# A change to a kernel

A Trainium2 kernel in raw Bass. Each change is traced through the code before it is run; then its result is given, and at the end why.

## The inputs

From the reference program:

~~~python
D_MODEL = 1024
BATCH = 1
SEQ = 512
DEPTH = 2
GRID_W = 64
CTX_LEN = 256
MLA_HEADS = 8
MLA_NOPE = 64
MLA_ROPE = 32
MLA_QK = MLA_NOPE + MLA_ROPE
MLA_V = 64
MLA_Q_RANK = 768
MLA_KV_RANK = 256
MLA_WIDTH = MLA_HEADS * MLA_V
MLA_SCALE = 1.0 / math.sqrt(MLA_QK)
NA_HEADS = 4
NA_HEAD_DIM = 64
NA_WIDTH = NA_HEADS * NA_HEAD_DIM
NA_WIN_R = 8
NA_WIN_C = 16
NA_SCALE = 1.0 / math.sqrt(NA_HEAD_DIM)
POOL_WINDOWS = (2, 4, 8, 16)
POOL_GROUPS = 4
POOL_GROUP_DIM = 64
POOL_WIDTH = POOL_GROUPS * POOL_GROUP_DIM
MIX_WIDTH = MLA_WIDTH + NA_WIDTH + POOL_WIDTH
IN_COLS = MLA_Q_RANK + MLA_KV_RANK + MLA_ROPE + 3 * NA_WIDTH + POOL_WIDTH
D_FF = 2816
N_MOD = 9
ROPE_BASE = 10000.0
Q_BLOCK = 128
EPS = 1e-6
kernel_name = "hybrid_mla_natten_pool_macaron_dit"
_drawn_inputs = setup_inputs
def setup_inputs(seed: int = 0) -> dict:
    key = jax.random.key(seed)
    ks = jax.random.split(key, 24)
    f32 = jnp.float32
    L = DEPTH
    def nrm(k, shape, s):
        return jax.random.normal(k, shape, f32) * s
    return {
        "x": nrm(ks[0], (BATCH, SEQ, D_MODEL), 1.0),
        "c": nrm(ks[1], (BATCH, D_MODEL), 1.0),
        "ctx": nrm(ks[2], (BATCH, CTX_LEN, D_MODEL), 1.0),
        "c_ctx": nrm(ks[3], (D_MODEL,), 1.0),
        "w_mod": nrm(ks[4], (L, D_MODEL, N_MOD * D_MODEL), 0.5 * D_MODEL ** -0.5),
        "b_mod": nrm(ks[5], (L, N_MOD * D_MODEL), 0.02),
        "w_ffn_gate": nrm(ks[6], (L, 2, D_MODEL, D_FF), D_MODEL ** -0.5),
        "w_ffn_up": nrm(ks[7], (L, 2, D_MODEL, D_FF), D_MODEL ** -0.5),
        "w_ffn_down": nrm(ks[8], (L, 2, D_FF, D_MODEL), D_FF ** -0.5),
        "w_in": nrm(ks[9], (L, D_MODEL, IN_COLS), D_MODEL ** -0.5),
        "g_cq": 1.0 + nrm(ks[10], (L, MLA_Q_RANK), 0.05),
        "w_q_up": nrm(ks[11], (L, MLA_Q_RANK, MLA_HEADS * MLA_QK), MLA_Q_RANK ** -0.5),
        "g_ckv": 1.0 + nrm(ks[12], (L, MLA_KV_RANK), 0.05),
        "w_kv_up": nrm(ks[13], (L, MLA_KV_RANK, MLA_HEADS * (MLA_NOPE + MLA_V)), MLA_KV_RANK ** -0.5),
        "g_mla_q": 1.0 + nrm(ks[14], (L, MLA_QK), 0.05),
        "g_mla_k": 1.0 + nrm(ks[15], (L, MLA_QK), 0.05),
        "g_na_q": 1.0 + nrm(ks[16], (L, NA_HEAD_DIM), 0.05),
        "g_na_k": 1.0 + nrm(ks[17], (L, NA_HEAD_DIM), 0.05),
        "na_rpb": nrm(ks[18], (L, NA_HEADS, 2 * NA_WIN_R - 1, 2 * NA_WIN_C - 1), 0.1),
        "w_pool": nrm(ks[19], (L, POOL_GROUPS, POOL_GROUP_DIM, POOL_GROUP_DIM), POOL_GROUP_DIM ** -0.5),
        "pool_scale": 1.0 + nrm(ks[20], (L, POOL_WIDTH), 0.05),
        "w_out": nrm(ks[21], (L, MIX_WIDTH, D_MODEL), MIX_WIDTH ** -0.5),
    }
def setup_inputs(seed=0):
    import zlib
    import numpy as np
    out = dict(_drawn_inputs(seed))
    spreads = {}
    factors = {'ctx': 3.042,
     'g_cq': 8.0,
     'g_ckv': 8.0,
     'g_mla_q': 8.0,
     'g_mla_k': 8.0,
     'g_na_q': 8.0,
     'g_na_k': 8.0,
     'na_rpb': 25.055,
     'pool_scale': 5.949}
    for name, (base, spread) in spreads.items():
        noise = np.random.default_rng([zlib.crc32(name.encode()), seed]).standard_normal(out[name].shape)
        drawn = base * np.exp(spread * noise) if base else spread * noise
        out[name] = __import__('jax').numpy.asarray(drawn.astype(out[name].dtype))
    for name, factor in factors.items():
        out[name] = (out[name] * factor).astype(out[name].dtype)
    return out
~~~

## The kernel

This version passes the check below. Parts that the changes do not touch are left out, as marked.

~~~python
from contextlib import ExitStack
import numpy as np
import concourse.bass as bass
from concourse import mybir
F32 = mybir.dt.float32
F32R = mybir.dt.float32r
ALU = mybir.AluOpType
ACT = mybir.ActivationFunctionType
AX_X = mybir.AxisListType.X
P = 128
D_MODEL = 1024
KD = D_MODEL // P
SEQ, CTX = 512, 256
TOK = SEQ + CTX
# ... lines 15 to 18 left out
QK = NOPE + ROPE
Q_RANK, KV_RANK = 768, 256
MLA_SCALE = QK ** -0.5
NA_HEADS, NA_DIM, WIN_R, WIN_C = 4, 64, 8, 16
# ... lines 23 to 40 left out
STATS = 6
V_BMOD, V_GCQ, V_GCKV, V_PSC, V_GQ, V_GK, V_GNQ, V_GNK = 0, 72, 78, 80, 82, 83, 84, 85
PAD = 8
POOLW = PAD + CTX + PAD + SEQ + PAD
# ... lines 45 to 60 left out
UNITS = [units_of(l) for l in range(DEPTH)]
# ... lines 62 to 66 left out
PIECES = [("qn", KD, 2560, NA_WIDTH, c * P, P) for c in range(2)] + [("kn", KD, 0, NA_WIDTH, c * P, P) for c in range(2)] + \
# ... lines 68 to 71 left out
T_P = len(MIX_TILES)
T_WO = T_P + len(PIECES)
PIECE_OF = {"qn": (0, 2, 2560, NA_WIDTH, NA_WIDTH, KD), "kn": (2, 4, 0, NA_WIDTH, NA_WIDTH, KD),
            "vn": (4, 7, 2304, VN_PITCH, VN_PITCH, KD), "q0": (7, 9, 0, HALF_Q, HALF_Q, KQ),
# ... lines 76 to 78 left out
REGION_AFTER = {2: ("ckv", 1), 4: "qn", 7: "kn", 9: "vn", 11: "q0"}
# ... lines 80 to 82 left out
N_START = SEQ // P + CTX // P + 2
_o = N_START
for _l in range(DEPTH):
    for _fi in range(2):
# ... lines 87 to 90 left out
        if _fi == 0:
# ... lines 92 to 94 left out
            WIDTHS += [chunks * m for _, chunks, _, _, _, m in PIECES] + [KD * P] * KD
# ... lines 96 to 133 left out
def last_pair(inst, half):
    return max((v0 + b - 1 for _, b, _, v0 in FF_SEGS[inst][half] if v0 is not None), default=None)
FF_EXTRA = [[19, 31], [None] * 2, [None] * 2, [None] * 2]
def program(nc, x, c, ctx_in, c_ctx, w_mod, w_mod_rows, b_mod, w_gate, w_up, w_down, w_in, g_cq, w_q_up, g_ckv, w_kv_up,
            g_mla_q, g_mla_k, g_na_q, g_na_k, na_rpb, w_pool, pool_scale, w_out,
            k_ident, k_cos, k_sin, k_invcnt, out):
    with ExitStack() as ctx:
        def sem(name):
            return ctx.enter_context(nc.semaphore(name))
        base = (nc.sbuf_base + 63) // 64 * 64
        place = {}
        def sb(name, shape, dt, at=None, off=0):
            nonlocal base
            size = int(np.prod(shape[1:])) * 4
            if at is None:
                start, base = base, base + (size + 31) // 32 * 32
            else:
                start = place[at][0] + off
                assert off + size <= place[at][1] + 0, (name, off, size, place[at])
            place[name] = (start, size)
            return nc.alloc_sbuf_tensor_at(name, shape, dt, offset=start)
# ... lines 155 to 202 left out
        y_f = sb("y_f", [P, 6, TOK], F32, "harea", KD * TOK * 4)
# ... lines 204 to 223 left out
        na_hi = sb("na_hi", [P, 2, BIAS_COLS], F32R, "wring", 13 * TOK * 4)
        mod_raw = sb("mod_raw", [P, 2, D_MODEL], F32)
        cs_rows = sb("cs_rows", [P, 2, D_MODEL], F32)
        yp_f = sb("yp_f", [P, 2, TOK], F32, "mod_raw", 0)
        cos_t = sb("cos_t", [P, SEQ // P, ROPE], F32)
        sin_t = sb("sin_t", [P, SEQ // P, ROPE], F32)
        gain_r = sb("gain_r", [P, DEPTH, 2, ROPE], F32)
        turn = sb("turn", [P, 2, 2, SEQ // P, ROPE], F32, "mod_raw", 2 * TOK * 4)
        kr_t = sb("kr_t", [P, TOK // P, ROPE], F32)
        kr_n = sb("kr_n", [P, TOK // P, ROPE], F32)
# ... lines 234 to 240 stand in the diff
        eps = sb("eps", [P, 1], F32)
        mod_first = sb("mod_first", [P, KD, START_MOD * P], F32, "sarea", 0)
        mod_rows = sb("mod_rows", [P, START_MOD // MOD_GROUP, MOD_GROUP * P], F32, "harea", KD * TOK * 4)
        crows = sb("crows", [P, P], F32, "scratch", 3 * TOK * 4)
        vrows = sb("vrows", [P, DEPTH, P], F32, "sarea", START_MOD * KD * P * 4)
        vecs = sb("vecs", [P, DEPTH, P], F32)
        vecs_half = sb("vecs_half", [P, DEPTH, P], F32)
        cs = sb("cs", [P, KD, 2], F32)
        mod = sb("mod", [P, DEPTH * MOD_TILES, 2], F32)
        mv = sb("mv", [P, 3, KD, 2], F32)
        pair = [ctx.enter_context(nc.psum_tensor(f"pair{i}", [P, 1024], F32)) for i in range(2)]
        pmid = ctx.enter_context(nc.psum_tensor("pmid", [P, 1024], F32))
        psum2 = ctx.enter_context(nc.psum_tensor("psum2", [P, 1024], F32))
        mod_row_ps = [x[0:2, a:a + MOD_GROUP * P] for x in (pmid, psum2) for a in (0, 512)]
# ... lines 255 to 269 left out
        n_sq, n_acc, n_sum, n_std, n_rstd = (sem(f"n_{k}") for k in ("sq", "acc", "sum", "std", "rstd"))
# ... lines 271 to 280 left out
        c_sq, c_added, c_hi, c_sum, c_read, c_root = (sem(f"c_{k}") for k in ("sq", "added", "hi", "sum", "read", "root"))
        u_sq, u_sum, u_std, u_rec, u_t = (sem(f"u_{k}") for k in ("sq", "sum", "std", "rec", "t"))
        k_summed, k_refined, v_done, v_free = sem("k_summed"), sem("k_refined"), sem("v_done"), sem("v_free")
        kr_out, kr_sq, kr_sum, kr_turn = (sem(f"kr_{k}") for k in ("out", "sq", "sum", "turn"))
# ... lines 285 to 288 left out
        a_s, a_max, a_exp, a_rsum, a_copied, a_t, a_pth, a_ptl, a_pv, a_out = (
            sem(f"a_{k}") for k in ("s", "max", "exp", "rsum", "copied", "t", "pth", "ptl", "pv", "out"))
        a_added, na_stacked = sem("a_added"), sem("na_stacked")
# ... lines 292 to 301 left out
        def split_hi(eng, t, w, done, raw=w_raw):
# ... lines 303 to 308 left out
        def split_lo(eng, t, w, raw=w_raw):
# ... lines 310 to 316 left out
        def product(eng, t, o, chunks, lhs, rhs, cols, at=lambda a: a):
            products(eng, [(t, o, lhs)], chunks, rhs, cols, None, at)
        def products(eng, outs, chunks, rhs, cols, before_chunk=None, at=lambda a: a):
# ... lines 320 to 363 left out
        def pool_chunks(n):
            return sum(1 for i in range(n) if on_pool(i))
# ... lines 366 to 377 left out
        def tail_square(eng, q, e, o):
            j, p = e % 2, e // 2
            a, b, _ = norm_parts(q)[p]
# ... lines 381 to 390 left out
        def norm_add(eng, q, k):
# ... lines 392 to 394 left out
            eng.tensor_tensor(acc[:, 0:w], acc[:, 0:w], sq[:, k.odd, 0:w], ALU.add).then_inc(n_acc, 1)
        def tail_add(eng, q, e):
            a, b, _ = norm_parts(q)[e // 2]
            eng.wait_ge(n_sq, squares_at(q) + KD - 2 + e + 1)
            eng.wait_ge(n_acc, adds_at(q) + KD - 2 + e + 1)
            eng.tensor_tensor(acc[:, a:b], acc[:, a:b], sq[:, e % 2, a:b], ALU.add).then_inc(n_acc, 1)
        def tail_residual(eng, q, e, o):
# ... lines 402 to 408 left out
            eng.scalar_tensor_tensor(x, pair[o.odd][:, a:b], mv[:, 2, KD - 2 + j, m:m + 1], x, ALU.mult, ALU.add)\
               .then_inc(acc_free[o.odd] if p else tail_read, 1)
        SUM_AT = TOK
        def norm_tokens(q, p):
            a, b, _ = norm_parts(q)[p]
            return range(a // P, b // P)
        def norm_sum(eng, q, p):
# ... lines 416 to 418 left out
            for tc in norm_tokens(q, p):
                last = eng.matmul(psum2[:, SUM_AT + tc:SUM_AT + tc + 1], acc[:, tc * P:(tc + 1) * P], ones[:, 0:1],
                                  start=True, stop=True)
            last.then_inc(n_sum, 1)
        def norm_std(eng, q, p):
            t = norm_tokens(q, p)
            eng.wait_ge(n_sum, sums_at(q) + (p + 1 if norms[q]["tail"] else 2))
            eng.activation(nstat[:, 0, t.start:t.stop], psum2[:, SUM_AT + t.start:SUM_AT + t.stop], ACT.Sqrt, bias=eps[:, 0:1],
                           scale=1.0 / D_MODEL).then_inc(n_std, 1)
        def norm_rstd(eng, q, p):
            t = norm_tokens(q, p)
            eng.wait_ge(n_std, sums_at(q) + p + 1)
            eng.reciprocal(nstat[:, 1, t.start:t.stop], nstat[:, 0, t.start:t.stop]).then_inc(n_rstd, 1)
        def norm_spread(eng, q, p):
# ... lines 433 to 435 left out
            for tc in norm_tokens(q, p):
                last = eng.transpose(psum2[:, tc * P:(tc + 1) * P], nstat[:, 1, tc:tc + 1].broadcast_to([P, P]), ident[:, :])
# ... lines 438 to 443 left out
        def norm_scale(eng, q, p, k):
# ... lines 445 to 452 left out
            eng.scalar_tensor_tensor(t, xT[:, k, a:b], mv[:, 0, k, m:m + 1], psum2[:, a:b], ALU.mult, ALU.mult)\
# ... lines 454 to 460 left out
        def norm_lo(eng, q, p, k):
# ... lines 462 to 465 left out
            eng.scalar_tensor_tensor(h_lo[:, k, a:b], t, mv[:, 1, k, m:m + 1], h_hi[:, k, a:b].bitcast(F32),
                                     ALU.add, ALU.subtract).then_inc(n_lo, 1)
# ... lines 468 to 471 left out
        def part_products(eng, o, chunks, lhs, rhs, a, b, before=None, done=None):
# ... lines 473 to 484 left out
        def tail_pe(eng, q, tiles, chunks, rhs):
# ... lines 486 to 491 left out
            for p, (a, b, _) in enumerate(norm_parts(q)):
# ... lines 493 to 502 left out
        def open_pe(eng, q, tiles, cols):
# ... lines 504 to 509 left out
            (a, b, _), (a2, b2, _) = norm_parts(q)
# ... lines 511 to 541 left out
        def open_act(eng, q, tiles=None, rest=True):
# ... lines 543 to 565 left out
        def open_dve(eng, q, tiles=None, rest=True):
# ... lines 567 to 598 left out
        def open_pool(eng, q, tiles):
            (t6, o6), _ = tiles
# ... lines 601 to 628 left out
        def mod_vectors(eng, l, b):
            mod_ready(eng, l * MOD_TILES + (3 * b + 2) * KD)
            for which, group, add in ((0, 3 * b + 1, 1.0), (1, 3 * b, 0.0)):
                u = l * MOD_TILES + group * KD
                for j in range(2):
                    eng.scalar_tensor_tensor(mv[:, which, :, j], mod[:, u:u + KD, j], add,
                                             vecs[:, l, V_BMOD + group * KD:V_BMOD + (group + 1) * KD],
                                             ALU.add, ALU.add).then_inc(mv_ready, 1)
        def gate_vectors(eng, l, b):
# ... lines 638 to 640 left out
            for j in range(2):
                eng.scalar_tensor_tensor(mv[:, 2, :, j], mod[:, u:u + KD, j], 1.0 if b == 1 else 0.5,
                                         bias[:, l, V_BMOD + group * KD:V_BMOD + (group + 1) * KD],
                                         ALU.mult, ALU.add).then_inc(gate_ready, 1)
# ... lines 645 to 652 left out
        def mod_turn(eng):
            eng.wait_ge(mod_row_act, START_MOD // MOD_GROUP // 2)
            eng.wait_ge(mod_row_dve, START_MOD // MOD_GROUP // 2)
            for u in range(START_MOD):
                row = mod_rows[0:2, u // MOD_GROUP, u % MOD_GROUP * P:(u % MOD_GROUP + 1) * P]
                last = eng.transpose(pmid[:, 2 * u:2 * u + 2], row, ident[0:2, 0:2])
# ... lines 659 to 668 left out
        def cs_spread_out(eng, j):
# ... lines 670 to 672 left out
            for k in range(KD):
                last = eng.transpose(pmid[:, k * P:(k + 1) * P], cs[:, k, j:j + 1].broadcast_to([P, P]), ident[:, :])
# ... lines 675 to 678 left out
        def mod_dot(eng, v, a):
# ... lines 680 to 682 left out
            for j in range(2):
                if not (v.stride == 0 and v.const == PAIR_0 and a + j == 0):
                    eng.wait_ge(mod_step, v.n(-PAIR_0) * PAIR_STEPS + (2 * a + j))
                eng.scalar_tensor_tensor(pmid[:, 0:D_MODEL], mod_raw[:, a, :], 1.0, cs_rows[:, j, :], ALU.mult, ALU.mult,
# ... lines 687 to 700 left out
        def ff_pe(eng, inst):
            cols, at = (PARTS[:1], lambda a: a) if inst == 3 else (EVEN, even_at)
            for half in range(2):
                n0, o0 = FF_T0[inst] + 30 * half, FF_O0[inst] + 30 * half
                for a, b, _, v0 in FF_SEGS[inst][half]:
# ... lines 706 to 734 left out
        def out_turn(eng, d):
# ... lines 736 to 739 left out
            for g in range(SEQ // P):
                last = eng.transpose(BANKS[d % 4][:, g * P:(g + 1) * P], xT[:, d, g * P:(g + 1) * P], ident[:, :])
# ... lines 742 to 746 left out
        def out_store(eng, i, rows):
# ... lines 748 to 750 left out
            for r in rows:
# ... lines 752 to 796 left out
        def ff_act(eng, inst):
            w = ff_cols(inst)[-1][1]
            eng.preload_act_table_set("silu_and_others")
            for half in range(2):
                n0, o0 = FF_T0[inst] + 30 * half, FF_O0[inst] + 30 * half
                s0 = (2 * inst + half) * HALF
                for a, b, _, _ in FF_SEGS[inst][half]:
# ... lines 804 to 835 left out
        def residual(eng, o, d, cols):
            eng.wait_ge(acc_done, o.n(1))
            for a, b, p, at in cols:
                last = eng.scalar_tensor_tensor(
                    xT[:, bass.ds(d, 1), a:b].rearrange("p a t -> p (a t)"), pair[o.odd][:, at:at + b - a],
                    mv[:, 2, bass.ds(d, 1), p], xT[:, bass.ds(d, 1), a:b].rearrange("p a t -> p (a t)"),
                    ALU.mult, ALU.add)
            last.then_inc(acc_free[o.odd], 1)
        def ff_dve(eng, inst):
# ... lines 845 to 847 left out
            for half in range(2):
                n0, o0 = FF_T0[inst] + 30 * half, FF_O0[inst] + 30 * half
                s0 = (2 * inst + half) * HALF
                for a, b, _, v0 in FF_SEGS[inst][half]:
                    for i in steps(eng, a, b):
# ... lines 853 to 864 left out
                        eng.tensor_tensor(into, up, gate, ALU.mult).then_inc(acc_free[(o + 1).odd], 1)
# ... lines 866 to 893 left out
        def mo(l, kind, c=0):
            return Nth(0, 1, MIX_O0[l] + (MIX_FEATURES + len(UNITS[l]) if kind == "wo" else MIX_OUT[kind, c]))
        def tile_at(n):
            return sum(1 for kind, _ in MIX_ORDER[0:n] if kind != "wpool")
# ... lines 898 to 911 left out
        for l in range(DEPTH):
            dve_n, act_n = EV_DVE[-1], EV_ACT[-1]
            for kind, g, t in UNITS[l]:
# ... lines 915 to 917 left out
                for _ in range(TURNS[kind]):
# ... lines 919 to 927 left out
            Q_UNITS.append(Q_UNITS[-1] + sum(1 for unit in UNITS[l] if unit[0] == "q"))
        BANKS = [pmid[:, 0:512], pmid[:, 512:1024], psum2[:, 0:512], psum2[:, 512:1024]]
# ... lines 930 to 936 left out
        def latent_product(eng, t, dst, a, d):
            _, _, off, pitch, n, chunks = PIECE_OF["kv"]
# ... lines 939 to 963 left out
        def value_lo(eng, l, t):
            eng.wait_ge(v_hi_done, TOK // P * l + t + 1)
            eng.scalar_tensor_tensor(token_values(1, t), value_heads(l, t), c_stat[:, 3, t:t + 1],
                                     token_values(0, t).bitcast(F32), ALU.mult, ALU.subtract).then_inc(v_free, 1)
        def unit_product(eng, l, u):
            kind, g, t = UNITS[l][u]
            o = uo(l, u)
            _, p_end, off, pitch, n, chunks = PIECE_OF[unit_key(UNITS[l][u])]
# ... lines 972 to 986 left out
        def unit_turn(eng, l, u):
# ... lines 988 to 1002 left out
            for b in range(TURNS[kind]):
# ... lines 1004 to 1010 left out
                for m, src in enumerate(blocks[4 * b:4 * b + 4]):
                    last = eng.transpose(turn_bank(l, u, b)[0:src.shape[-1], m * P:(m + 1) * P], src, ident[:, :])
# ... lines 1013 to 1018 left out
        def mix_pe(eng, l):
            t0 = MIX_T0[l]
            open_pe(eng, X_NORM[l, 1], [(Nth(0, 1, t0 + n), mix_outs(l, n)[0]) for n in range(2)], len(q_cols(l)))
            for n, (kind, c) in enumerate(MIX_ORDER):
# ... lines 1023 to 1041 left out
                if (kind, c) == ("ckv", 0):
                    latent_sum(eng, l, acc_q, q_width(l), psum2[:, 0:6], 5)
            n = len(UNITS[l])
            for s in range(n + 2):
                if s < n:
                    unit_product(eng, l, s)
                if s == 0:
                    latent_sum(eng, l, acc_k, TOK, psum2[:, 512:518], 6)
# ... lines 1050 to 1072 left out
        def mix_tile_load(eng, l, n):
            t = Nth(0, 1, MIX_T0[l] + n)
            if n >= T_P:
                kind, chunks, _, _, c0, m = PIECES[n - T_P]
# ... lines 1077 to 1080 left out
                if kind == "q":
                    i = n - T_P - PIECE_OF["q0"][0]
                    src = w_q_up[l].rearrange("(k p) n -> p k n", p=P)[:, :, i * m:(i + 1) * m]
                else:
                    col = {"qn": C_QN, "kn": C_KN, "vn": C_VN, "kr": C_KR - NA_WIDTH}[kind] + c0
# ... lines 1086 to 1105 left out
        def wo_load(eng, l, t, raw=w_raw):
# ... lines 1107 to 1109 left out
        def mix_sp(eng, l):
# ... lines 1111 to 1120 left out
            nb = att_chunks(l)
# ... lines 1122 to 1135 left out
            eng.wait_ge(a_out, (ATT_C0[l] + 6 * nb) // 2)
# ... lines 1137 to 1139 left out
        def piece_views(l, p):
            _, chunks, off, pitch, c0, m = PIECES[p]
            t = Nth(0, 1, MIX_T0[l] + T_P + p)
            hi, lo = (x[:, off:off + chunks * pitch].rearrange("p (k m) -> p k m", k=chunks)[:, :, c0:c0 + m]
                      for x in (reg_hi, reg_lo))
            return t, w_raw[:, t.odd, 0:chunks * m].rearrange("p (k m) -> p k m", k=chunks), hi, lo
        def piece_hi(eng, l, p):
            t, raw, hi, _ = piece_views(l, p)
# ... lines 1148 to 1176 left out
        def pool_parts(l):
            return ((0, SEQ, 2 * PAD + CTX), (SEQ, TOK, PAD))[:len(q_cols(l))]
# ... lines 1179 to 1189 left out
        def mix_act(eng, l):
            t0 = MIX_T0[l]
            for n, (kind, c) in enumerate(MIX_ORDER):
# ... lines 1193 to 1199 left out
                if kind in ("cq", "ckv"):
                    o = outs[0]
                    i, added, w, acc_x, hi, _, gain = latent(l, kind, c)
# ... lines 1203 to 1270 left out
            eng.wait_ge(a_out, y_done(l, 5))
# ... lines 1272 to 1280 left out
        def mix_dve(eng, l):
            t0 = MIX_T0[l]
            eng.wait_ge(gain_scaled, 4)
            for n, (kind, c) in enumerate(MIX_ORDER):
# ... lines 1285 to 1292 left out
                if kind == "pool":
# ... lines 1294 to 1296 left out
                    if q_width(l) == TOK:
                        eng.tensor_copy(pu[:, PAD:PAD + CTX], pair[o.odd][:, SEQ:TOK])
                    eng.tensor_copy(pu[:, 2 * PAD + CTX:2 * PAD + CTX + SEQ].rearrange("p (r g c) -> p g r c", r=ROWS, c=COLS),
                                    pair[o.odd][:, 0:SEQ].rearrange("p (g r c) -> p g r c", r=ROWS, c=COLS))\
                       .then_inc(acc_free[o.odd], 1)
                elif kind == "wpool":
                    eng.wait_ge(wp_done, 2 * l + c + 1)
                    eng.tensor_scalar(yp_f[:, c, 0:q_width(l)], pmid[:, 0:q_width(l)], vecs[:, l, V_PSC + c:V_PSC + c + 1],
                                      None, ALU.mult).then_inc(wp_read, 1)
                else:
# ... lines 1307 to 1309 left out
                    eng.scalar_tensor_tensor(lo[:, c, 0:w], pair[o.odd][:, 0:w], gain, hi[:, c, 0:w].bitcast(F32),
                                             ALU.mult, ALU.subtract).then_inc(acc_free[o.odd], 1)
# ... lines 1312 to 1320 left out
                if kind in ("cq", "ckv") and c:
# ... lines 1322 to 1324 left out
                    eng.tensor_tensor(acc_x[:, 0:w], acc_x[:, 0:w], sq[:, added % 2, 0:w], ALU.add).then_inc(c_added, 1)
            m = q_tiles(l)
            eng.wait_ge(c_sum, 2 * l + 1)
            eng.tensor_scalar(c_stat[:, 0, 0:m], psum2[:, 0:m], EPS / Q_RANK, EPS * EPS, ALU.mult, ALU.add)\
               .then_inc(c_read, 1)
            units = UNITS[l]
            for s in range(len(units) + 2):
                if s < len(units):
# ... lines 1333 to 1336 left out
                    else:
                        heads = 8 if kind == "k" else 4
                        eng.wait_ge(u_sq, nu + 1)
                        eng.tensor_reduce(u_stat[:, nu % 2, 0, 0:heads], unit_squares(kind, nu), AX_X, ALU.add)\
                           .then_inc(k_summed if kind == "k" else u_sum, 1)
                        if kind == "k":
                            eng.wait_ge(k_summed, TOK // P * l + t + 1)
                            eng.wait_ge(c_read, C_READS * l + 5)
                            eng.tensor_scalar(u_stat[:, nu % 2, 0, :], u_stat[:, nu % 2, 0, :], c_stat[:, 6, t:t + 1], None,
                                              ALU.add).then_inc(u_sum, 1)
                if s >= 2 and units[s - 2][0] in ("qn", "kn"):
                    kind_e, _, t_e = units[s - 2]
                    at, gain = (0, V_GNQ) if kind_e == "qn" else (2, V_GNK)
                    eng.wait_ge(u_t, TURN_AT[l][s - 2] + 1)
                    eng.tensor_scalar(na_f[:, at:at + 2, t_e * P:(t_e + 1) * P],
                                      turn_bank(l, s - 2)[:, 0:2 * P].rearrange("p (h t) -> p h t", h=2),
                                      vecs[:, l, gain:gain + 1], None, ALU.mult).then_inc(ev_dve, 1)
                if s == 2:
                    eng.wait_ge(c_sum, 2 * (l + 1))
                    eng.tensor_scalar(c_stat[:, 1, 0:6], psum2[:, 512:518], 1.0 / KV_RANK, EPS, ALU.mult, ALU.add)\
                       .then_inc(c_read, 1)
                if s == 3:
                    eng.wait_ge(c_root, l + 1)
                    eng.reciprocal(c_stat[:, 3, 0:6], c_stat[:, 2, 0:6]).then_inc(c_read, 1)
                if s < len(units) and units[s] == ("q", 0, 0):
                    eng.wait_ge(kr_sq, l + 1)
                    eng.tensor_reduce(c_stat[:, 4, 0:6], kr_n[:, :, :], AX_X, ALU.add).then_inc(kr_sum, 1)
                    eng.wait_ge(kr_sum, l + 1)
                    eng.tensor_scalar(c_stat[:, 5, 0:6], c_stat[:, 4, 0:6], QK * EPS, None, ALU.add).then_inc(c_read, 1)
                    eng.wait_ge(c_read, C_READS * l + 4)
                    eng.tensor_tensor(c_stat[:, 6, 0:6], c_stat[:, 5, 0:6], c_stat[:, 1, 0:6], ALU.mult).then_inc(c_read, 1)
                if s < len(units) and kind != "vn":
                    rec = u_stat[:, nu % 2, 2, 0:heads]
                    spread = lambda d: rec.unsqueeze(2).broadcast_to([P, heads, d])
                    eng.wait_ge(u_std, nu + 1)
                    eng.reciprocal(rec, u_stat[:, nu % 2, 1, 0:heads]).then_inc(u_rec, 1)
                    eng.wait_ge(u_rec, nu + 1)
                    if kind == "k":
                        done = 3 * (TOK // P * l + t)
                        tmp = u_stat[:, nu % 2, 3, :]
                        eng.scalar_tensor_tensor(tmp, rec, -0.5 / QK, rec, ALU.mult, ALU.mult).then_inc(k_refined, 1)
                        eng.wait_ge(k_refined, done + 1)
                        eng.tensor_tensor(tmp, tmp, u_stat[:, nu % 2, 0, :], ALU.mult).then_inc(k_refined, 1)
                        eng.wait_ge(k_refined, done + 2)
                        eng.scalar_tensor_tensor(rec, tmp, 1.5, rec, ALU.add, ALU.mult).then_inc(k_refined, 1)
# ... lines 1382 to 1385 left out
                    if kind in ("qn", "kn"):
                        eng.tensor_tensor(na_st[:, i % 3, :].rearrange("p (h d) -> p h d", d=NA_DIM), unit_heads(kind, o),
                                          spread(NA_DIM), ALU.mult).then_inc(acc_free[o.odd], 1)
                    elif kind == "q":
                        eng.tensor_tensor(q_st[:, i % 3, :].rearrange("p (h d) -> p h d", d=QK), unit_heads(kind, o),
                                          spread(QK), ALU.mult).then_inc(acc_free[o.odd], 1)
                    else:
                        st = k_st[:, t % 3, :].rearrange("p (h d) -> p h d", d=QK)
                        eng.tensor_tensor(st[:, :, 0:NOPE], unit_heads(kind, o), spread(NOPE), ALU.mult)\
                           .then_inc(acc_free[o.odd], 1)
                        eng.wait_ge(kr_turn, l + 1)
                        eng.tensor_tensor(st[:, :, NOPE:], kr_n[:, t, :].unsqueeze(1).broadcast_to([P, heads, ROPE]),
                                          spread(ROPE), ALU.mult).then_inc(k_staged, 1)
# ... lines 1399 to 1420 left out
        def turned_halves(eng, dst, src, table, h, part):
            view = lambda x: x.rearrange("p t (a h d) -> p t a h d", a=2, h=2)
            eng.tensor_tensor(view(dst)[:, :, :, h, :], view(src)[:, :, :, 1 - h, :], table(h), ALU.mult).then_inc(part, 1)
        def turn_tables(eng, l):
            eng.wait_ge(table_loaded, 16 * (2 + 2 * DEPTH))
            eng.wait_ge(mod_step, mod_pairs_before(l) * PAIR_STEPS)
            for which in range(2):
                gain = gain_r[:, l, which, :]
                eng.tensor_tensor(turn[:, which, 0, :, :], cos_t[:, :, :], gain.unsqueeze(1).broadcast_to([P, SEQ // P, ROPE]),
                                  ALU.mult).then_inc(turn_ready, 1)
                for h in range(2):
                    view = lambda x: x.rearrange("p t (a h d) -> p t a h d", a=2, h=2)[:, :, :, h, :]
                    swapped = gain.rearrange("p (a h d) -> p a h d", a=2, h=2)[:, :, 1 - h, :]
                    eng.tensor_tensor(view(turn[:, which, 1, :, :]), view(sin_t[:, :, :]),
                                      swapped.unsqueeze(1).broadcast_to([P, SEQ // P, 2, ROPE // 4]), ALU.mult)\
                       .then_inc(turn_ready, 1)
            eng.wait_ge(turn_ready, 6 * (l + 1))
        def turn_keys(eng, l):
# ... lines 1439 to 1441 left out
            eng.tensor_tensor(kr_n[:, 0:n, :], kr_t[:, 0:n, :], turn[:, 1, 0, :, :], ALU.mult).then_inc(q_part, 1)
            for h in range(2):
                turned_halves(eng, kr_tmp[:, :, :], kr_t[:, 0:n, :], halves, h, q_part)
            eng.tensor_tensor(kr_n[:, n:, :], kr_t[:, n:, :],
                              gain_r[:, l, 1, :].unsqueeze(1).broadcast_to([P, CTX // P, ROPE]), ALU.mult).then_inc(q_part, 1)
            eng.wait_ge(q_part, part + 4)
            eng.tensor_tensor(kr_n[:, 0:n, :], kr_n[:, 0:n, :], kr_tmp[:, :, :], ALU.add).then_inc(q_part, 1)
            eng.wait_ge(q_part, part + 5)
            eng.wait_ge(c_root, l + 1)
            eng.tensor_tensor(kr_n[:, :, :], kr_n[:, :, :], c_stat[:, 2, 0:6].unsqueeze(2).broadcast_to([P, TOK // P, ROPE]),
                              ALU.mult).then_inc(kr_turn, 1)
        def turn_queries(eng, l):
            heads, part, first = MLA_HEADS // 2, PARTS_TURNED[l] + 5, first_unit(l, "q")
            for u, (kind, g, t) in enumerate(UNITS[l]):
# ... lines 1456 to 1460 left out
                if t * P >= SEQ:
                    eng.tensor_tensor(src, src, gain_r[:, l, 0, :].unsqueeze(1).broadcast_to([P, heads, ROPE]), ALU.mult)\
# ... lines 1463 to 1467 left out
                eng.tensor_tensor(direct, src, turn[:, 0, 0, t, :].unsqueeze(1).broadcast_to([P, heads, ROPE]), ALU.mult)\
                   .then_inc(q_part, 1)
                table = turn[:, 0, 1, t, :].rearrange("p (a h d) -> p a h d", a=2, h=2)
                for h in range(2):
                    turned_halves(eng, crossed, src,
                                  lambda h: table[:, :, h, :].unsqueeze(1).broadcast_to([P, heads, 2, ROPE // 4]), h, q_part)
                part += 3
                eng.wait_ge(q_part, part)
                eng.tensor_tensor(src, direct, crossed, ALU.add).then_inc(q_turned, 1)
        def mix_pool(eng, l):
            done = pool_steps(l, 0)
            for c in range(2):
# ... lines 1480 to 1484 left out
                for at in (0, PAD + CTX, 2 * PAD + CTX + SEQ):
# ... lines 1486 to 1489 left out
                begin = 0 if q_width(l) == TOK else PAD + CTX
                src, cur, lo, hi = pu, 0, begin, POOLW
                for reach in ((1, 1) if c == 0 else (1, 1, 2, 4)):
                    back, ahead = (1, 0) if src is pu else (reach, reach)
                    lo, hi = lo + back, hi - ahead
                    eng.tensor_tensor(ps[cur][:, lo:hi], src[:, lo - back:hi - back], src[:, lo + ahead:hi + ahead],
                                      ALU.add).then_inc(pool_step, 1)
# ... lines 1497 to 1505 left out
                for g in range(2):
                    r = slice(g * 64, g * 64 + 64)
                    eng.tensor_tensor(ps[0][r, a:b], ps[g][r, a:b], inv_cnt[r, a:b], ALU.mult).then_inc(pool_step, 1)
# ... lines 1509 to 1516 left out
        def att_chunks(l):
            return 12 if l < DEPTH - 1 else 8
        ATT_C0 = [0, 6 * 12]
        ATT_SPLITS = 26
        def chunk_info(l, c):
            pair_n, c = divmod(c, att_chunks(l))
            per = att_chunks(l) // 2
            j, q0 = c // per, (c % per) * P
            kind, i = ("mla", pair_n) if pair_n < 4 else ("na", pair_n - 4)
            return kind, i, j, q0, (((SEQ - P * near(kind, q0)[1], SEQ), PARTS[1]) if q0 < SEQ else PARTS[1:])
        def near(kind, q0):
            if q0 >= SEQ:
                return 0, 0
            first, end = NEAR[q0 // P] if kind == "na" else (0, SEQ // P)
            return first, end - first
# ... lines 1532 to 1537 stand in the diff
            kind, i, j, q0, _ = chunk_info(l, c)
            return (2 * i + j if kind == "mla" else MLA_HEADS + 2 * i + j), q0 == 0
        def group_first(l, g):
            per = att_chunks(l) // 2
            return g * per
        GROUPS = MLA_HEADS + NA_HEADS
        def na_rows(g):
            j = (g - MLA_HEADS) % 2
            return slice(j * NA_DIM, (j + 1) * NA_DIM), slice((1 - j) * NA_DIM, (2 - j) * NA_DIM)
        def splits(g, w=TOK):
            qh, ql, kh, kl = att_set[g % 2]
# ... lines 1549 to 1565 left out
        def biased(l, c):
            kind, _, _, q0, _ = chunk_info(l, c)
            return kind == "na" and q0 < SEQ
        def bias_tables(l, c):
            kind, i, j, _, _ = chunk_info(l, c)
            return 4 * l + 2 * i + j + 1
        def bias_at(l, s):
            nb = att_chunks(l)
            per = nb // 2
            return {nb + 3: (0, 0), 2 * nb + 3: (0, 1), 4 * nb + per + 2: (1, 0), 5 * nb + 2: (1, 1)}.get(s)
        def latent_parts(l, c):
            return sum(1 for layer in range(l + 1) for x in range(c if layer == l else n_chunks(layer))
                       if chunk_info(layer, x)[3] < SEQ)
        Y_ORDER = [0, 1, 6, 7, 2, 3, 4, 5]
        def y_split_at(l, s):
            (pair_n, at), per = divmod(s, att_chunks(l)), att_chunks(l) // 2
            return {(1, 7): [0], (2, 7): [1], (3, per + 1): [6], (3, per + 2): [7], (3, per + 3): [2],
                    (4, 7): [3], (5, 7): [4]}.get((pair_n, at), [])
        def y_done(l, k):
            return (ATT_C0[l] + (k + 1) * att_chunks(l)) // 2
        def y_src(k, w):
            return y_f[:, k, 0:w] if k < 6 else yp_f[:, k - 6, 0:w]
# ... lines 1588 to 1593 left out
        def attention_pe(eng, l):
            c0, n = ATT_C0[l], n_chunks(l)
# ... lines 1596 to 1600 left out
            for s in range(n + 4):
                if s == 2:
                    eng.wait_ge(v_free, TOK // P * (l + 1))
                if s < n:
                    kind, i, j, q0, keys = chunk_info(l, s)
                    g, new = att_group(l, s)
                    qh, ql, kh, kl = att_set[g % 2]
                    rows = slice(0, QK) if kind == "mla" else slice(0, 2 * NA_DIM)
# ... lines 1609 to 1612 left out
                    wait_if(eng, a_exp, c0 + s - 1)
                    for a, b in keys:
                        dst, q, d = pair[s % 2][:, a:b], slice(q0, q0 + P), moved(kind, q0, a)
                        eng.matmul(dst, qh[rows, q], kh[rows, a + d:b + d], start=True, stop=False)
                        if kind == "mla":
                            eng.matmul(dst, qh[rows, q], kl[rows, a:b], start=False, stop=False)
                        last = eng.matmul(dst, ql[rows, q], kh[rows, a + d:b + d], start=False,
                                          stop=not (biased(l, s) and a < SEQ))
                    if biased(l, s):
                        first, a = BIAS_FIRST[q0 // P], keys[0][0]
# ... lines 1623 to 1627 left out
                if 2 <= s < n + 2:
                    c = s - 2
                    keys = chunk_info(l, c)[4]
                    eng.wait_ge(a_exp, c0 + c + 1)
                    for a, b in keys:
# ... lines 1633 to 1635 left out
                        else:
                            wait_if(eng, a_ptl, c0 + c)
                        for k in range(a // P, b // P):
                            last = eng.transpose(pmid[:, k * P:(k + 1) * P], prob[:, c % 3, k * P:(k + 1) * P], ident[:, :])
                        last.then_inc((a_latent_t, a_t)[part], 1)
                if s >= 4:
                    b, part = (s - 4) // 2, s % 2
                    kind, i, j, q0, keys = chunk_info(l, 2 * b)
                    tiles = [[k for k in range(TOK // P) if k >= SEQ // P or 0 <= k - near(kind, x)[0] < near(kind, x)[1]]
                             for x in (q0, q0 + P)]
                    kc = sorted(set(tiles[0] + tiles[1]), key=lambda k: (k >= SEQ // P, not all(k in t for t in tiles), k))
# ... lines 1647 to 1657 stand in the diff
                        c1, c2 = [h for h in range(2) if k in tiles[h]][0], [h for h in range(2) if k in tiles[h]][-1] + 1
                        dst, slots = both[:, c1:c2, :], slice(2 * (b % 2) + c1, 2 * (b % 2) + c2)
                        ph, pl = pt_hi[:, k, slots, :], pt_lo[:, k, slots, :]
                        first, end = k == kc[0], k == kc[-1]
                        if first:
                            eng.matmul(dst, vals[:, k, :], ph, start=True, stop=False)
                        last = eng.matmul(dst[0:V_DIM], vals[:, k, 0:V_DIM], pl, start=False, stop=False)
                        if not first:
                            last = eng.matmul(dst, vals[:, k, :], ph, start=False, stop=end)
                    if part:
                        last.then_inc(a_pv, 1)
        def attention_split_hi(eng, l, g, which=slice(None)):
            for src, hi, lo in splits(g, q_width(l))[1][which]:
                eng.activation(hi, src, ACT.Copy).then_inc(a_hi, 1)
        def attention_act(eng, l):
            c0, n = ATT_C0[l], n_chunks(l)
            eng.wait_ge(ev_dve, EV_DVE[l + 1])
            for s in range(n + 5):
                for k in y_split_at(l, s):
                    if k < 6:
                        eng.wait_ge(a_out, y_done(l, k))
                    y_hi(eng, l, k)
                if 2 <= s < n + 2:
                    c = s - 2
                    if c >= 4:
                        eng.wait_ge(a_pv, c0 // 2 + (c - 4) // 2 + 1)
                    kind, _, _, q0, keys = chunk_info(l, c)
                    for a, b in keys:
                        d = moved(kind, q0, a)
                        if a < SEQ:
                            eng.wait_ge(a_latent_t, latent_parts(l, c) + 1)
                        else:
                            eng.wait_ge(a_t, c0 + c + 1)
# ... lines 1691 to 1693 left out
                if s >= 5 and s % 2 and s < n + 4:
                    b = (s - 5) // 2
                    kind, i, j, q0, _ = chunk_info(l, 2 * b)
                    r, other, bank = slice(j * 64, j * 64 + 64), slice(64 - j * 64, 128 - j * 64), (b % 2) * 512
                    eng.wait_ge(a_pv, c0 // 2 + b + 1)
                    eng.activation(y_f[r, i if kind == "mla" else 4 + i, q0:q0 + 2 * P], psum2[other, bank:bank + 2 * P],
                                   ACT.Copy).then_inc(a_copied, 1)
                if s < n:
                    kind, i, j, q0, keys = chunk_info(l, s)
                    a, b = keys[0][0], TOK
                    eng.wait_ge(a_max, c0 + s + 1)
                    wait_if(eng, a_t, c0 + s - 2)
                    eng.activation(prob[:, s % 3, a:b], pair[s % 2][:, a:b], ACT.Exp, bias=stat[:, s % STATS, 0:1], accum_out=stat[:, s % STATS, 1:2]).then_inc(a_exp, 1)
# ... lines 1707 to 1714 left out
                for delay in range(3):
                    g, new = att_group(l, s - delay) if 0 <= s - delay < n else (0, False)
                    if new and g + 1 < GROUPS:
                        if delay == 0:
                            eng.wait_ge(a_s, c0 + s)
# ... lines 1720 to 1743 left out
        def attention_dve(eng, l):
            c0, n = ATT_C0[l], n_chunks(l)
# ... lines 1746 to 1748 left out
            for t in VALUES_AT[1]:
                value_lo(eng, l, t)
            for s in range(n + 5):
                if s < n:
                    a, b = chunk_info(l, s)[4][0][0], TOK
                    eng.wait_ge(a_s, c0 + s + 1)
                    eng.tensor_reduce(stat[:, s % STATS, 0:1], pair[s % 2][:, a:b], AX_X, ALU.max, negate=True).then_inc(a_max, 1)
                if s >= 6 and s % 2 == 0:
                    b = (s - 6) // 2
                    kind, i, j, q0, _ = chunk_info(l, 2 * b)
# ... lines 1759 to 1767 stand in the diff
                    for a, b in keys:
                        d = moved(kind, q0, a)
                        if a < SEQ:
                            eng.wait_ge(a_latent_hi, latent_parts(l, c) + 1)
                        else:
                            eng.wait_ge(a_pth, c0 + c + 1)
                        eng.tensor_tensor(pt_lo[:, (a + d) // P:(b + d) // P, c % 4, :],
                                          pmid[:, a:b].rearrange("p (k q) -> p k q", q=P),
                                          pt_hi[:, (a + d) // P:(b + d) // P, c % 4, :].bitcast(F32), ALU.subtract)\
                           .then_inc(a_latent_lo if a < SEQ else a_ptl, 1)
                if n + 1 <= s < n + 3:
                    t = Nth(0, 1, MIX_T0[l] + T_WO + s - n - 1)
                    eng.wait_ge(w_hi_done, t.n(1))
                    eng.tensor_tensor(wo_lo[:, s - n - 1, :], wo_first[:, t.odd, :], wo_hi[:, s - n - 1, :].bitcast(F32),
                                      ALU.subtract).then_inc(w_lo_done, 1)
                if 1 <= s <= n and s % 2 == 0:
                    c = s - 1
                    eng.wait_ge(a_exp, c0 + c + 1)
# ... lines 1786 to 1792 stand in the diff
            cols = slice(n * MOD_GROUP * P, (n + 1) * MOD_GROUP * P)
            for h in range(2):
                k = slice(h * KD // 2, (h + 1) * KD // 2)
                eng.dma_start(mod_first[:, k, cols], w_mod[0].rearrange("(k p) m -> p k m", p=P)[:, k, cols])\
                   .then_inc(mod_first_loaded[n][h], 16)
        @block.sync
        def _(sp):
            sp.dma_start(crows[0:KD, :], c.rearrange("a (k p) -> (a k) p", p=P)).then_inc(c_loaded, 16)
            sp.dma_start(crows[KD:2 * KD, :], c_ctx.rearrange("(k p) -> k p", p=P)).then_inc(c_loaded, 16)
            sp.dma_start(ident[:, :], k_ident).then_inc(const_loaded, 16)
# ... lines 1803 to 1826 left out
        def _(pool):
# ... lines 1828 to 1848 left out
        def _(pe):
            pe.wait_ge(const_loaded, 16)
            pe.wait_ge(c_loaded, 32)
            pe.transpose(psum2[:, 512:512 + 2 * KD], crows[0:2 * KD, :], ident[0:2 * KD, 0:2 * KD]).then_inc(c_turned, 1)
            pe.wait_ge(cs_ready, 2)
            mod_product(pe, MOD_ORDER[0])
            for o in range(TOK // P):
# ... lines 1856 to 1858 left out
                for k in range(KD):
                    last = pe.transpose(pair[o % 2][:, k * P:(k + 1) * P], x_rows[:, o, k * P:(k + 1) * P], ident[:, :])
# ... lines 1861 to 1865 left out
            for l in range(DEPTH):
                o = TOK // P + l
                pe.wait_ge(acc_free[o % 2], o // 2)
                pe.transpose(pair[o % 2][:, 0:P], vrows[:, l, :], ident[:, :]).then_inc(acc_done, 1)
# ... lines 1870 to 1880 left out
        def _(act):
# ... lines 1882 to 1884 left out
            act.activation(ident_r[:, :], ident[:, :], ACT.Copy).then_inc(ident_ready, 1)
            act.wait_ge(c_turned, 1)
            for j in range(2):
                act.activation(cs[:, :, j], psum2[:, 512 + j * KD:512 + (j + 1) * KD], ACT.Silu).then_inc(cs_ready, 1)
# ... lines 1889 to 1910 left out
        def _(dve):
# ... lines 1912 to 1930 left out
            dve.tensor_scalar(vecs_half[:, :, :], vecs[:, :, :], 0.5, None, ALU.mult).then_inc(vec_half_ready, 1)
            dve.wait_ge(vec_half_ready, 1)
            for col, scale in ((V_GQ, MLA_SCALE), (V_GNQ, NA_SCALE)):
                gains = vecs[:, :, col:col + 1].rearrange("p l a -> p (l a)")
                dve.tensor_scalar(gains, gains, scale, None, ALU.mult).then_inc(gain_scaled, 1)
# ... lines 1936 to 1957 left out
def constants():
    ident = np.eye(P, dtype=np.float32)
# ... lines 1960 to 1970 left out
    for g in range(POOL_G):
        w = 2 << g
        for start, n in ((PAD, CTX), (2 * PAD + CTX, SEQ)):
# ... lines 1974 to 1976 left out
    return dict(k_ident=ident, k_cos=cos, k_sin=sin, k_invcnt=inv)
# ... lines 1978 to 1981 left out
        first, end = NEAR[group]
# ... lines 1983 to 2004 left out
~~~

## The check

Each version is built for the chip and then run in the instruction-level simulator with its race detector on. The run must end, and the outputs must be finite and agree with the reference within bounds. A version can fail by a data race, a semaphore race, a deadlock, NaN or inf, wrong values, a read of memory that it has not written, or a refusal by the build. The simulator fills memory that was never written with NaN and refuses most reads of bytes that still belong to an earlier tile. The race detector takes semaphore waits and drains, with what follows from them, as order. Queue order serves between TensorE's matmuls and transposes, except in the row-tile case below; on another engine it does not order a compute instruction's write after an earlier compute instruction's read, whatever the distance. It also counts as data races, when nothing orders them, two engines on one PSUM bank and 32-partition quadrant, reads included; two matmuls from different row tiles of one tiling mode into one bank and quadrant; and two Pool instructions in which different Q7 cores both read or both write the same 16 partitions, the cores being counted from each operand's start partition. A wait on an engine's compute instruction covers its earlier compute instructions. Most reads of SBUF or PSUM bytes last written under another tensor's name are refused, padding included.

## Change 1, to the kernel above

~~~diff
--- before.py
+++ after.py
@@ -234,7 +234,8 @@
         kr_tmp = sb("kr_tmp", [P, SEQ // P, ROPE], F32)
         u_stat = sb("u_stat", [P, 2, 4, MLA_HEADS], F32)
         c_stat = sb("c_stat", [P, 7, 8], F32)
-        stat = sb("stat", [P, STATS, 3], F32)
+        stat = sb("stat", [P, STATS, 2], F32)
+        heads_rec = sb("heads_rec", [P, 2, SEQ // P + CTX // P, 2], F32)
         nstat = sb("nstat", [P, 2, TOK // P], F32)
         ident = sb("ident", [P, P], F32)
         ones = sb("ones", [P, P], F32)
@@ -1532,6 +1533,10 @@
         def moved(kind, q0, a):
             first, n = near(kind, q0)
             return first * P - (SEQ - n * P) if a < SEQ else 0
+        def pair_at(l, c):
+            return c // att_chunks(l)
+        def second_heads(l, b):
+            return sum(chunk_info(l, 2 * x)[2] for x in range(b))
         def n_chunks(l):
             return 6 * att_chunks(l)
         def att_group(l, c):
@@ -1647,11 +1652,13 @@
                     if part == 0:
                         eng.wait_ge(a_ptl, c0 + 2 * b + 2)
                         wait_if(eng, a_out, c0 // 2 + b - 1)
-                        eng.wait_ge(a_rsum, c0 + 2 * b + 2)
-                        for h in range(2):
-                            at = (b % 2) * 512 + (2 + h) * P
-                            eng.transpose(psum2[:, at:at + P], stat[:, (2 * b + h) % STATS, 2:3].broadcast_to([P, P]),
-                                          ident[:, :])
+                        if j:
+                            eng.wait_ge(a_rsum, c0 + 2 * b + 2)
+                            for h in range(2):
+                                at = (b % 2) * 512 + (2 + h) * P
+                                both_heads = heads_rec[:, pair_at(l, 2 * b) % 2, q0 // P + h, :]
+                                eng.transpose(psum2[:, at:at + P], both_heads.unsqueeze(2).broadcast_to([P, 2, P // 2]),
+                                              ident[:, :])
                     vals = v_both[:, :, 2 * i + j, :] if kind == "mla" else vn_both[i][:, :, j, :]
                     both = psum2[:, (b % 2) * 512:(b % 2) * 512 + 2 * P].rearrange("p (c q) -> p c q", c=2)
                     for k in kc[:len(kc) // 2] if part == 0 else kc[len(kc) // 2:]:
@@ -1759,9 +1766,13 @@
                     r, bank = slice(j * 64, j * 64 + 64), (b % 2) * 512
                     y = y_f[r, i if kind == "mla" else 4 + i, q0:q0 + 2 * P]
                     eng.wait_ge(a_copied, c0 // 2 + b + 1)
-                    eng.tensor_tensor(y, y, psum2[r, bank:bank + 2 * P], ALU.add).then_inc(a_added, 1)
-                    eng.wait_ge(a_added, c0 // 2 + b + 1)
-                    eng.tensor_tensor(y, y, psum2[r, bank + 2 * P:bank + 4 * P], ALU.mult).then_inc(a_out, 1)
+                    if j == 0:
+                        eng.tensor_tensor(y, y, psum2[r, bank:bank + 2 * P], ALU.add).then_inc(a_out, 1)
+                    else:
+                        eng.tensor_tensor(y, y, psum2[r, bank:bank + 2 * P], ALU.add).then_inc(a_added, 1)
+                        eng.wait_ge(a_added, c0 // 4 + second_heads(l, b) + 1)
+                        y = y_f[:, i if kind == "mla" else 4 + i, q0:q0 + 2 * P]
+                        eng.tensor_tensor(y, y, psum2[:, bank + 2 * P:bank + 4 * P], ALU.mult).then_inc(a_out, 1)
                 if 2 <= s < n + 2:
                     c = s - 2
                     kind, _, _, q0, keys = chunk_info(l, c)
@@ -1786,7 +1797,9 @@
                     if c >= STATS:
                         eng.wait_ge(a_pv, c0 // 2 + (c - STATS) // 2 + 1)
                     two = slice((c - 1) % STATS, (c - 1) % STATS + 2)
-                    eng.reciprocal(stat[:, two, 2:3], stat[:, two, 1:2]).then_inc(a_rsum, 2)
+                    _, _, j, q0, _ = chunk_info(l, c - 1)
+                    eng.reciprocal(heads_rec[:, pair_at(l, c) % 2, q0 // P:q0 // P + 2, j:j + 1], stat[:, two, 1:2])\
+                       .then_inc(a_rsum, 2)
         blocks = ["ff0", "mix0", "ff1", "ff2", "mix1", "ff3"]
         block = ctx.enter_context(nc.Block())
         def first_mod_load(eng, n):
~~~

### Trace

1. The diff, in order.
- Allocation: `stat` goes from [P, 6, 3] to [P, 6, 2]. `heads_rec` [P, 2, 6, 2] is new.
- Helpers: `pair_at` (c over chunks per pair) and `second_heads` (count of earlier b with j = 1).
- PE: the wait on `a_rsum` and both transposes now run only for j = 1. They read both heads from `heads_rec` and write psum2 columns bank+256 to bank+511.
- DVE output: j = 0 only adds and increments `a_out`. j = 1 adds (`a_added`), waits, and multiplies all 128 rows (`a_out`).
- DVE reciprocal: the destination moves from `stat` column 2 to `heads_rec[:, pair%2, q0//P.., j]`.

2. Space. `sb` rounds to 32 bytes. `stat` was 72, so 96; it is now 48, so 64. `heads_rec` is 2·6·2·4 = 96 bytes. The growth is 64 bytes per partition, too small for a sum. Neither tensor uses `at`, so neither overlays anything.

3. Indices of the reciprocal. In layer 0 `att_chunks` is 12 and per is 6. For c = 1, chunk_info(0) gives j 0, q0 0: slots 0:2. For c = 5, chunk 4 has q0 512: slots 4:6, the last of six. For c = 7, chunk 6 has j 1, q0 0. For c = 71, chunk 70 gives pair 5, j 1, q0 512, slot half 1. In layer 1 per is 4 and q0 reaches 256 on even chunks. `two` starts at 0, 2 or 4 and stays inside 6. Source and destination are both [P, 2, 1]. Chunks c-1 and c lie in one pair since 12 and 8 are even.

4. Is every value written before the transposes read it? PE at j = 1 waits `a_rsum, c0 + 2 * b + 2`. For layer 0, b = 3: 8 means chunks 0 to 7 are done, at `.then_inc(a_rsum, 2)` each. The transposes for h = 0, 1 read slots q0//P + h with q0 = 0: column 0 from chunks 0, 1 and column 1 from chunks 6, 7. The wait covers both. For b = 5 the slots are 4 and 5, from chunks 4, 5, 10, 11, and the wait is for 12. In layer 1, b = 2: 72 + 6 = 78, chunks 0 to 5; the read needs 0, 1 and 4, 5. Closed.

5. Can a reciprocal overwrite `heads_rec` while PE still reads it? The same half returns two pairs later. Pair 2, c = 25 waits `a_pv` at (25-6)//2 + 1 = 10, so b = 9 is finished; pair 0's last transposes belong to b = 5. Across layers, layer 1's c = 1 has no `a_pv` wait of its own since c < STATS. Half 0 was last read for pair 4 at b = 29, and DVE at layer 0's c = 71 waited for (65)//2 + 1 = 33. Half 1, last read at b = 35 of layer 0, is rewritten at layer 1 c = 9, which waits 36 + 1 + 1 = 38. Closed by `eng.wait_ge(a_pv, c0 // 2 + (c - STATS) // 2 + 1)`.

6. What rested on the removed `a_rsum` wait for j = 0? PE still waits `a_ptl, c0 + 2 * b + 2`, produced by DVE at its step 2b+3. The reciprocal of chunks 2b, 2b+1 stands at DVE step 2b+2, earlier. A wait covers an engine's earlier instructions, so the old order remains. For `stat` column 1, ACT's exp at s writes slot s%6 after `a_max, c0 + s + 1`. That max stands after the reciprocal of chunk s-6, whose step is at most s-4. Column 0 is rewritten by DVE after `a_s`, which follows PE's wait `a_exp, c0 + s - 1`; the old bias read was at s-6. Closed.

7. Layout of the transpose. `both_heads` is [P, 2]; with the broadcast [P, 2, 64] free position m holds head m//64. The Trainium skill (TensorE page) gives `out = in.T @ identity`, so output row m is head m//64's reciprocal over 128 queries. Rows 0:64 get head 0 and 64:128 head 1, matching `r = slice(j * 64, j * 64 + 64)`. The operand has partition dim 0 and free steps 1 and 0, a legal pattern with 128 elements against an output of 128 partitions. The only unproved matter is whether the builder takes a three-dimensional `in_`; the printed lines show three-dimensional TensorE inputs only for matmul's moving side.

8. Accumulation bits. For j = 1 the transposes come first, then `start=True` on the value matmul. The PSUM page says first_mm clears bits over the bank and not data, so columns 256:512 survive. The later matmuls write only columns 0:256. For j = 0 columns 256:512 hold older data and nobody reads them: that branch has only the add.

9. DVE multiplication at j = 1 reads y rows 0:64 as well. Layer 0, b = 3: ACT copied rows 0:64 for q0 = 0 at b = 0 and DVE added them at b = 0. The in-place multiply needs both adds complete. It waits `a_added, c0 // 4 + second_heads(l, b) + 1` = 0 + 0 + 1, the increment from the add just before. That wait covers the earlier DVE add too, which closes read-after-write and write-after-read on one queue. The DVE page warns that its drain alone would not.

10. `a_added` counts. Layer 0 has 36 b, of which 18 have j = 1: b = 3, 4, 5, 9 and so on; b = 9 waits 4, b = 35 waits 18. Layer 1 has c0//4 = 18 and pattern 0, 0, 1, 1: b = 2 waits 19, b = 3 waits 20, b = 23 waits 30. Each equals the increments issued by then; DVE is the only incrementer, and no deadlock appears.

11. `a_out` still rises once per b on either branch. The PE bank reuse waits b-1, meaning b-2 is complete, and both users have the bank b%2. At layer 1, b = 0 waits 35, so b = 34 in bank 0 is finished. For j = 0, the add is DVE's last read of the bank. `y_done(0, 0)` = 6 covers the multiply of b = 5, so `y_hi` gets normalised rows of both heads; no printed reader takes one half of a pair early.

12. PSUM conflict from the wider multiply? It touches all quadrants of bank b%2. ACT's copy of that bank is before it by `a_copied`, ACT's next visit needs `a_pv` of b+2, and PE's next writes need `a_out` of b. In SBUF, ACT's following copies go to another q0 or another i. Only one multiply input is in PSUM, and y and psum2 both start at partition 0. Closed.

13. Values. Head 0's rows stay unnormalised until b+3 (b+2 in layer 1). Exponentials are at most about 1 after the max bias, so sums over 768 keys stay small. Reassigning `j, q0` in the last DVE block harms nothing printed, since each step's users unpack them anew.

14. Weighing. No fault follows from the printed lines. The riskiest new access is the 128-row multiply, which relies on adds from two different b; the `a_added` wait closes it, while `a_rsum` closes the reads of `heads_rec`. What remains open is the builder's view of the three-dimensional transpose input. The forecast is a pass.

Verdict before the run: it passes the check (chance of passing: 88 in 100).

### Result

The version was refused by the build.

~~~text
AssertionError: matmul: the stationary operand (lhsT) lowers to [[24, 128], [1, 2], [0, 64]], which must be a [K, M] pattern with exactly one free dimension (got 3 dims including the partition dim); slice or rearrange lhsT so its free dims merge (the compiler back end: "RHS AP can only have one free dimension")
  line 1861, in program: @block.tensor
  line 1892, in _: mix_pe(pe, int(b[3]))
  line 1055, in mix_pe: attention_pe(eng, l)
  line 1660, in attention_pe: eng.transpose(psum2[:, at:at + P], both_heads.unsqueeze(2).broadcast_to([P, 2, P // 2]),
~~~

## Trying a fix

The message refuses the stationary operand of the new transpose. Its pattern [[24, 128], [1, 2], [0, 64]] is `both_heads.unsqueeze(2).broadcast_to([P, 2, P // 2])`: 24 is a row of `heads_rec` (2·6·2 elements), 1 steps over the two heads, and 0 repeats each one 64 times. Steps 1 and 0 cannot merge, and lhsT may have one free dimension only. Step 7 left this open, yet called the pattern legal. The changed `eng.transpose` line set it off. A repair can build the two-headed block from one-dimensional broadcasts. Storing 128 repeated columns per chunk would cost much SBUF, whose room is not shown. Writing head 1 over all 128 rows, then head 0 over rows 0:64, needs no storage and starts both outputs at partition 0.

~~~diff
--- before.py
+++ after.py
@@ -1658,6 +1658,7 @@
                                 at = (b % 2) * 512 + (2 + h) * P
                                 both_heads = heads_rec[:, pair_at(l, 2 * b) % 2, q0 // P + h, :]
-                                eng.transpose(psum2[:, at:at + P], both_heads.unsqueeze(2).broadcast_to([P, 2, P // 2]),
-                                              ident[:, :])
+                                for head, width in ((1, P), (0, P // 2)):
+                                    eng.transpose(psum2[0:width, at:at + P],
+                                                  both_heads[:, head:head + 1].broadcast_to([P, width]), ident[:, :])
                     vals = v_both[:, :, 2 * i + j, :] if kind == "mla" else vn_both[i][:, :, j, :]
                     both = psum2[:, (b % 2) * 512:(b % 2) * 512 + 2 * P].rearrange("p (c q) -> p c q", c=2)
~~~

Each operand is now [P, 1] broadcast along one free dimension, as the kernel's old transpose was. Both use all 128 input rows, so they share a row tile and queue order places head 0 over head 1 in rows 0:64; rows 64:128 keep head 1. The 64-row transpose must overwrite, as other transposes do. No semaphore count or SBUF size changes. The remaining risk is a fault in the wider multiply that the refusal hid. Chance of passing: 87 in 100.

The patched version passed the check.

The run confirms that the build takes transposes with one free dimension, and that the check passes with the 64-row write over the 128-row one; the patched version was not run on a chip. The patch cures the fault and keeps the single normalisation per pair of heads. It gives up the single transpose for both heads: each query block now takes two.

## Why change 1 failed

The rule, that the stationary operand must be [K, M] with exactly one free dimension, comes from the message. That the transpose input is the stationary side follows from the Trainium skill's TensorE page: a matmul is `lhsT.T @ rhs` and a transpose `in.T @ identity`. Before the change, `stat[..., 2:3].broadcast_to([P, P])` had a single free dimension, one value repeated at step 0. The order of the patched pair is also the PSUM page's: TensorE writes land in issue order.

On a chip. The build refuses this version, so no program exists and nothing reaches a chip.

The trace in hindsight. Step 7 went wrong. It called the operand with "free steps 1 and 0, a legal pattern" because its 128 elements match 128 output partitions. Counting elements does not show that the dims merge. The same step noted that three-dimensional inputs appear "only for matmul's moving side", which was the right suspicion, yet it was left as an open matter and step 14 forecast a pass.

The step already used `in.T @ identity`; set beside `lhsT.T @ rhs`, that names `both_heads` as the stationary operand.

The counts in steps 5, 10 and 11 hold on recount. The failing version itself was never run; the patched version keeps the waits that steps 4, 5 and 9 rest on, and it passed.

To carry over. When a change gives a TensorE transpose or matmul a new stationary operand, lower its free dims to steps and counts and check that they merge into one; a broadcast (step 0) behind a stepped dim does not.
